# A change to a kernel

A Trainium2 kernel in Tile. Each change is traced through the code before it is run; then its result is given, and at the end why.

## The inputs

From the reference program:

~~~python
D_MODEL = 1024
BATCH = 1
SEQ = 1024
DEPTH = 1
CHUNK = 64
N_ATTN_HEADS = 8
HEAD_DIM = 64
ATTN_WIDTH = N_ATTN_HEADS * HEAD_DIM
CONV_GROUPS = 8
CONV_WIDTH_CH = 512
CONV_K = 3
Q_BLOCK = 128
FFN_HIDDEN = int(math.ceil(8 * D_MODEL / 3 / 256) * 256)
RMS_EPS = 1e-6
_COLS = [ATTN_WIDTH, ATTN_WIDTH, ATTN_WIDTH, N_ATTN_HEADS,
         CONV_WIDTH_CH, CONV_WIDTH_CH, CONV_WIDTH_CH,
         D_MODEL, D_MODEL]
IN_COLS = sum(_COLS)
_SPLITS = list(np.cumsum(_COLS)[:-1])
kernel_name = "hybrid_shortconv_fox_sandwich_block"
_drawn_inputs = setup_inputs
def setup_inputs(seed: int = 0) -> dict:
    key = jax.random.key(seed)
    ks = jax.random.split(key, 12)
    f32 = jnp.float32
    def nrm(k, shape, fan_in):
        return jax.random.normal(k, shape, f32) * (fan_in ** -0.5)
    def gain(k):
        return 1.0 + 0.05 * jax.random.normal(k, (DEPTH, D_MODEL), f32)
    return {
        "x": jax.random.normal(ks[0], (BATCH, SEQ, D_MODEL), f32),
        "norm_mix_pre": gain(ks[1]),
        "norm_mix_post": gain(ks[2]),
        "w_in": nrm(ks[3], (DEPTH, D_MODEL, IN_COLS), D_MODEL),
        "b_f": 2.0 + 0.5 * jax.random.normal(ks[4], (DEPTH, N_ATTN_HEADS), f32),
        "conv_w": nrm(ks[5], (DEPTH, CONV_K, CONV_WIDTH_CH), CONV_K),
        "w_branch": nrm(ks[6], (DEPTH, 2, ATTN_WIDTH, D_MODEL), ATTN_WIDTH),
        "w_out": nrm(ks[7], (DEPTH, D_MODEL, D_MODEL), D_MODEL),
        "norm_ffn_pre": gain(ks[8]),
        "norm_ffn_post": gain(ks[9]),
        "w_gate_up": nrm(ks[10], (DEPTH, D_MODEL, 2 * FFN_HIDDEN), D_MODEL),
        "w_down": nrm(ks[11], (DEPTH, FFN_HIDDEN, D_MODEL), FFN_HIDDEN),
    }
def setup_inputs(seed=0):
    import zlib
    import numpy as np
    out = dict(_drawn_inputs(seed))
    spreads = {}
    factors = {}
    for name, (base, spread) in spreads.items():
        noise = np.random.default_rng([zlib.crc32(name.encode()), seed]).standard_normal(out[name].shape)
        drawn = base * np.exp(spread * noise) if base else spread * noise
        out[name] = __import__('jax').numpy.asarray(drawn.astype(out[name].dtype))
    for name, factor in factors.items():
        out[name] = (out[name] * factor).astype(out[name].dtype)
    return out
~~~

## The kernel

This version passes the check below. Parts that the changes do not touch are left out, as marked.

~~~python
from collections import defaultdict, deque
from contextlib import ExitStack
from types import SimpleNamespace
import concourse.bass as bass
import concourse.tile as tile
from concourse import mybir
from concourse.masks import make_identity, make_upper_triangular
from concourse._compat import with_exitstack
F32 = mybir.dt.float32
F32R = mybir.dt.float32r
AF = mybir.ActivationFunctionType
ALU = mybir.AluOpType
PSUM = bass.MemoryType.PSUM
DRAM = bass.MemoryType.DRAM
P = 128
S = 1024
D = 1024
KT = D // P
ST = S // P
NC = 512
H = 8
# ... lines 22 to 27 left out
EPS = 1e-6
ROOT = 1.0 / 32
# ... lines 30 to 33 left out
VF = AW + H
# ... lines 35 to 38 left out
def block_kernel(
# ... lines 40 to 42 left out
    norm_mix_pre: bass.AP,
    norm_mix_post: bass.AP,
    w_in: bass.AP,
    b_f: bass.AP,
# ... lines 47 to 54 left out
):
    n1, n2 = slice(0, NC), slice(NC, S)
    engines = ("tensor", "vector", "scalar", "gpsimd", "sync")
    strict = [()]
    class InOrder:
        def __init__(self, name):
            self.name, self.engine = name, getattr(bass_nc, name)
        def __getattr__(self, name):
            def call(*args, **kw):
                ins = getattr(self.engine, name)(*args, **kw)
                if self.name in strict[0] and ins is not None:
# ... lines 66 to 78 left out
    def pool(name, bufs=1, side="left", space=None):
        kw = dict(name=name, bufs=bufs)
        if space is not DRAM:
            kw["reuse_waits"] = "tile"
        if space is not None:
            kw["space"] = space
        else:
            kw["side"] = side
        stack = ExitStack()
        ctx.callback(stack.close)
        return stack.enter_context(tc.tile_pool(**kw)), stack.close
    def f32(ap):
        return ap.bitcast(F32)
# ... lines 92 to 95 left out
    def mul(o, a, b):
        nc.vector.tensor_tensor(o, a, b, op=ALU.mult)
    def copy(o, a):
        nc.scalar.activation(o, a, AF.Copy)
    def split(hi, lo, src):
        copy(hi, src)
        sub(lo, src, f32(hi))
    def mm3(ps, a, b, start, stop, **kw):
        ah, al = a
        bh, bl = b
        nc.tensor.matmul(ps, ah, bh, start=start, stop=False, **kw)
        nc.tensor.matmul(ps, ah, bl, start=False, stop=False, **kw)
        nc.tensor.matmul(ps, al, bh, start=False, stop=stop, **kw)
    cpool, _ = pool("const")
    stat, _ = pool("stat", 4, side="right")
    dpool, _ = pool("dram", space=DRAM)
    c_dram = dpool.tile([H, S], F32, name="c_dram")
    v_dram = dpool.tile([S, AW], F32, name="v_dram")
    x2_dram = dpool.tile([S, D], F32, name="x2_dram")
    qk_dram = [dpool.tile([2, P, S], F32, name=f"qk_dram{j}") for j in range(4)]
    ya_dram = [dpool.tile([P, S], F32, name=f"ya_dram{m}") for m in range(4)]
    a_dram = {
        o: [dpool.tile([2, P, NC], F32, name=f"a_dram{o}{g}") for g in range(NG)]
        for o in ("A11", "A12", "A22", "S1", "S2", "S3", "S4")
    }
    pre_dram = [dpool.tile([2, P, NC], F32, name=f"pre_dram{f}") for f in range(NPRE)]
    ri_dram = [dpool.tile([2, S], F32, name=f"ri_dram{j}") for j in range(4)]
    wt_dram = [dpool.tile([2, 4, P, 2, NC], F32, name=f"wt_dram{n}") for n in range(2)]
    w22_dram = dpool.tile([2, 4, P, NC], F32, name="w22_dram")
    sg_dram = [dpool.tile([2, P, S], F32, name=f"sg_dram{d}") for d in range(8)]
    cw = cpool.tile([P, 3, 4], F32, name="cw")
    bf = cpool.tile([P, H], F32, name="bf")
    ff = cpool.tile([P, ST, H], F32, name="ff")
    gcol = cpool.tile([P, KT], F32, name="gcol")
    ident = cpool.tile([P, P], F32, name="ident")
    make_identity(bass_nc, ident)
# ... lines 132 to 138 stand in the diff
    power = stat.tile([P, 8], F32, name="power", bufs=1)
    nc.gpsimd.memset(power, -0.5)
    pad(stat, 112, "pad_s")
    def bcast_row(row, p, **kw):
        g = p.tile([P, row.shape[-1]], F32, **kw)
        nc.sync.dma_start(g, row.partition_broadcast(P))
        return g
    def st_tile(name, w=1):
        return stat.tile([P, w], F32, tag=name, name=name)
    def rms_scale(ms, plus=EPS, tile_=st_tile, w=1, between=None):
        va = ms
        if plus is not None:
            va = tile_("va", w)
            nc.gpsimd.tensor_scalar(va, ms, plus, None, op0=ALU.add)
        r1 = tile_("r1", w)
        nc.gpsimd.tensor_tensor(r1, va, power[:, :w], op=ALU.pow)
        if between:
            between()
        return r1
    def with_eps(o, a, b):
        nc.vector.scalar_tensor_tensor(o, a, EPS, b, op0=ALU.add, op1=ALU.add)
    zp, z_close = pool("z", side="right")
    def z_tile(name, dt=F32, w=S):
        return zp.tile([P, S], dt, tag="z", name=name, bufs=2)[:, :w]
    h_pool, h_close = pool("h1", side="right")
    def h_pair(name, shape):
        return [h_pool.tile(shape, F32R, name=f"{name}{t}") for t in "hl"]
    hB11 = h_pair("hB11", [P, 4, NC])
    hT12 = h_pair("hT12", [P, 2, 4, NC])
    hB21 = h_pair("hB21", [P, 4, NC])
    hT34 = h_pair("hT34", [P, 2, 4, NC])
    hB22 = h_pair("hB22", [P, 4, NC])
    ax, ax_close = pool("ax", side="right")
# ... lines 172 to 182 stand in the diff
        return ap.tile([P, NC + P], F32, tag="b12", name="b12", bufs=2)
    def load_wv():
        k = len(wrs)
        if k < 4:
            wr = ax.tile([P, VF], F32, tag="wr", name="wr", bufs=4)
        else:
            wr = b12_tile()[:, :VF] if k < 6 else z_tile("wr", w=VF)
# ... lines 190 to 206 stand in the diff
        return av.tile([P, VF], F32, tag="vs", name="vs", bufs=2)
# ... lines 208 to 215 stand in the diff
        for _ in range(n):
            nc.tensor.matmul(
# ... lines 218 to 228 stand in the diff
        sub(wvl[:, k, :], wrs[k], f32(wvh[:, k, :]))
    def norm_sum(st):
        xt = xq.popleft()
        hn = ap.tile([P, D], F32, tag="hn", name="hn", bufs=2)
        ssq = st_tile("ssq")
        nc.scalar.activation(hn, xt, AF.Square, scale=ROOT, accum_out=ssq)
        return xt, hn, ssq
    def norm_rest(st, xt, hn, rs):
        nc.vector.scalar_tensor_tensor(hn, xt, rs, gm, op0=ALU.mult, op1=ALU.mult)
        if st + 3 < ST:
            xq.append(load_x(st + 3))
        return hn
# ... lines 241 to 264 stand in the diff
        def high(self, q):
# ... lines 266 to 274 stand in the diff
                hh, hl = (t[:, :, ss] for t in hb_)
                split(hh, hl, tps[q])
                ops.append((hh, hl))
            def rest():
                for q in range(2):
                    copy(hraw[:, 4 * q : 4 * q + 4, ss], tps[q])
            return ops, rest
        b12 = b12_tile()[:, :NC].rearrange("p (a b) -> p a b", b=P)
        b12h = ap.tile([P, 4, P], F32R, tag="b12h", name="b12h", bufs=2)
        b12l = ap.tile([P, 4, P], F32R, tag="b12l", name="b12l", bufs=2)
        split(b12h, b12l, tps[0])
        bot = [t[:, :, ss] for t in hB22]
        split(*bot, tps[1])
        copy(b12, tps[0])
        def rest():
            t12, t34 = (
                z_tile(n).rearrange("p (t k s) -> p t k s", t=2, k=4) for n in ("t12", "t34")
            )
            sub(t12[:, 0], b12, hraw[:, 0:4, ss])
            sub(t12[:, 1], tps[1], t12[:, 0])
            sub(t34[:, 0], tps[1], b12)
            sub(t34[:, 1], hraw[:, 4:8, ss], t12[:, 1])
            split(*(t[:, :, :, ss] for t in hT12), t12)
            split(*(t[:, :, :, ss] for t in hT34), t34)
        return [(b12h, b12l), bot], rest
    hv = VF // 2
    class Parts:
        def __init__(self, ops):
            self.ops, self.seen = ops, 0
            self.pv = psa.tile([P, 2, NC], F32, tag="pv", name="pv", bufs=2)
        def run(self, what, *ks):
            a, w = {"hh": (0, wvh), "lh": (1, wvh), "hl": (0, wvl)}[what]
            for k in ks:
                self.seen += 1
                for n in range(2):
                    nc.tensor.matmul(
                        self.pv[:, n, :hv], self.ops[k // 4][a][:, k % 4, :],
                        w[:, k, n * hv : (n + 1) * hv],
                        start=self.seen == 1, stop=self.seen == 3 * KT,
                    )
    def v_tile(st, ops):
        pv = psa.tile([P, 2, NC], F32, tag="pv", name="pv", bufs=2)
        for k in range(KT):
            src = ops[k // 4]
            for n in range(2):
                cs = slice(n * hv, (n + 1) * hv)
                mm3(
                    pv[:, n, :hv],
                    (src[0][:, k % 4, :], src[1][:, k % 4, :]),
                    (wvh[:, k, cs], wvl[:, k, cs]),
                    k == 0,
                    k == KT - 1,
# ... lines 327 to 444 stand in the diff
        if st + 1 < ST:
            cur = turn(st + 1, hn)
        if st + 2 < ST:
            hn = norm(st + 2)
        if st + 3 == ST:
            ax_close()
            w0, w0_close = pool("w0", side="right")
            def w0_tile(tag, dt=F32R):
                return w0.tile([P, KT, P], dt, tag=tag, name=tag, bufs=1)
            r0, h0, l0 = w0_tile("r0", F32), w0_tile("h0"), w0_tile("l0")
            nc.sync.dma_start(r0, win[:, C_Q : C_Q + P].rearrange("(k p) m -> p k m", p=P))
            split(h0, l0, r0)
        if st > 2:
            v_tile(st, ops)
            rest()
        else:
            v2 = Parts(ops)
            for q in range(2):
# ... lines 463 to 468 stand in the diff
    wpool, _ = pool("w")
    def flat(t):
        return t.rearrange("p a b -> p (a b)")
    def kblk(t):
        return t.rearrange("p (a b) -> p a b", b=P)
    def wtile(tag, bufs, dt=F32, shape=(P, KT, P)):
        return wpool.tile(list(shape), dt, tag=tag, name=tag, bufs=bufs)
    def raw_t():
        return wtile("raw", 3)
    def hi_t():
        return wtile("hi", 4, F32R)
    def lo_t():
        return wtile("lo", 3, F32R)
    def s4_t():
        return wtile("s4", 1, F32, (P, 4, P))
    def s4h_t():
        return wtile("s4h", 2, F32R, (P, 4, P))
    def s4l_t():
        return wtile("s4l", 2, F32R, (P, 4, P))
    def kmaj(src):
        return src.rearrange("(k p) m -> p k m", p=P)
    LO, UP = slice(0, 4), slice(4, 8)
    def prep_first(src1, there=None):
        if there is None:
# ... lines 493 to 495 left out
            split(h1, l1, r1)
        else:
            r1, h1, l1 = there
        return dict(A11=(h1[:, LO], l1[:, LO]), A12=(h1[:, UP], l1[:, UP])), r1
    def rest_steps(src2, r1):
# ... lines 501 to 505 left out
        s2, s3 = sx[:, LO], sx[:, UP]
# ... lines 507 to 509 left out
        sub(s2, s1, a11)
        s4 = s4_t()
        sub(s4, a12, s2)
        yield
        hx, lx = hi_t(), lo_t()
        split(hx, lx, sx)
        yield
        h2, l2 = hi_t(), lo_t()
        split(h2, l2, r2)
        yield
        h4, l4 = s4h_t(), s4l_t()
        split(h4, l4, s4)
        yield dict(
# ... lines 523 to 526 left out
    def prep_rest(src2, r1):
# ... lines 528 to 531 left out
        s2, s3 = sx[:, LO], sx[:, UP]
# ... lines 533 to 535 left out
        sub(s2, s1, a11)
        hx, lx = hi_t(), lo_t()
        split(hx, lx, sx)
        h2, l2 = hi_t(), lo_t()
        split(h2, l2, r2)
        s4 = s4_t()
        sub(s4, a12, s2)
        h4, l4 = s4h_t(), s4l_t()
        split(h4, l4, s4)
        return dict(
# ... lines 546 to 556 left out
    def bank(psp, name):
        return psp.tile([P, NC], F32, tag="mm", name=name)
    def prod(ps, w, b, first):
        (ah, al), (bh, bl) = w, b
        kw = {} if first else dict(skip_group_check=True)
        for k in range(4):
            mm3(
# ... lines 564 to 568 left out
                **kw,
# ... lines 570 to 572 left out
    def strassen_first(w, hb, psp, tmp):
# ... lines 574 to 576 left out
        copy(p1, b1)
        prod(b1, w["A12"], hb[B21], False)
        return b1, p1
    def strassen(w, hb, psp, tmp, p1=None, steps=None):
        def add_(*args):
            if steps is None:
# ... lines 583 to 588 left out
        if p1 is None:
# ... lines 590 to 592 left out
            copy(p1, b1)
# ... lines 594 to 600 left out
        if b1 is not None:
# ... lines 602 to 610 left out
    def wo_steps(k):
        both = []
        for tag, row in (("r0", k), ("l0", k + 4)):
            t = w0_tile(tag, F32)
            nc.sync.dma_start(flat(t), wout_d[row * P : (row + 1) * P, :])
            both.append(flat(t).rearrange("p (a b) -> p a b", a=2))
        yield
        a, b = both
# ... lines 619 to 629 left out
        for n, t in enumerate(both):
            yield
            h = flat(w0_tile("h0")).rearrange("p (a b) -> p a b", a=2)
            copy(h, t)
# ... lines 634 to 639 left out
    class Pairs:
        def __init__(self, srcs, prep=None):
            self.srcs = deque(srcs)
            self.q = deque()
            self.prep = prep or prep_pair
        def fill(self, n):
            while self.srcs and len(self.q) < n:
                self.q.append(self.prep(*self.srcs.popleft()))
        def get(self, n=2):
            self.fill(n)
            return self.q.popleft()
        def later(self):
            src1, src2 = self.srcs.popleft()
# ... lines 653 to 666 left out
    pad(t0_, 32, "pad_t")
# ... lines 668 to 680 left out
    def forget_sums():
# ... lines 682 to 686 left out
        nc.vector.scalar_tensor_tensor(na, ff, -1.0, ff, op0=ALU.mult, op1=ALU.min)
# ... lines 688 to 704 left out
        for st in range(1, ST):
            add(pre[:, st, :], pre[:, st - 1, :], logf[:, st - 1, :])
        return logf, pre
    def forget_store(logf, pre):
        cps = bank(psm, "cps")[:, : ST * H].rearrange("p (s h) -> p s h", s=ST)
        nc.tensor.matmul(cps, tri, logf, start=True, stop=False)
        nc.tensor.matmul(cps, ones, pre, start=False, stop=True)
        nc.vector.tensor_copy(cs_, cps.rearrange("p s h -> p h s"))
        ctp = bank(psm, "ctp")[:, :P]
        nc.tensor.transpose(ctp[: H * ST, :], cs_.rearrange("p h s -> p (h s)"), ident)
# ... lines 715 to 717 left out
    def cb_of(j, e, again=False):
        key = j, e, again
        if key not in cbs:
            if j % 2 and not again:
                cbs[key] = t1.tile([P, S], F32, tag="cb", name="cb", bufs=2)
            else:
                cbs[key] = rows4[:, e]
            nc.sync.dma_start(cbs[key], c_dram[2 * j + e].partition_broadcast(P))
        return cbs[key]
    cbs, qks, stacks, vs_, rsums = {}, {}, {}, {}, {}
    def k_load(j):
        kl = flat(lo_t()) if j % 2 else z_tile("kl", F32R)
        nc.sync.dma_start(f32(kl), qk_dram[j][1])
        qks[j] = [None, kl]
    def q_load(j):
        qks[j][0] = flat(raw_t()) if j else z_tile("q0")
# ... lines 734 to 736 left out
    def split_q(j, c):
        qq, (qh, ql, _, _) = qks[j][0], stacks[j]
        nc.scalar.activation(qh[:, c], qq[:, c], AF.Copy, scale=-0.125)
        return lambda: nc.vector.scalar_tensor_tensor(
            ql[:, c], qq[:, c], -0.125, f32(qh[:, c]), op0=ALU.mult, op1=ALU.subtract
        )
    def split_k(j, c):
        _, _, kh, kl = stacks[j]
        copy(kh[:, c], f32(kl[:, c]))
        if c.stop == S:
            return lambda: sub(kl, f32(kl), f32(kh))
    def load_v(j):
        if j:
            t = t1.tile([P, ST, P], F32, tag="v", name="v", bufs=2)
        else:
            t = z_tile("v0").rearrange("p (s c) -> p s c", c=P)
# ... lines 753 to 758 left out
    def qk_joined(j, i, s):
        qh, ql, kh, kl = stacks[j]
        sps_ = [pss.tile([P, 2, NC], F32, tag="S", name="sp", bufs=2) for _ in range(2)]
        both = [x.rearrange("p b k -> p (b k)") for x in sps_]
        w, n = (s + 1) * P, (i + 1) * P
        for x, o, k0, k1 in ((s, 0, 0, w), (i, w, 0, NC - w), (i, w, NC - w, n)):
            qi = slice(x * P, (x + 1) * P)
            for m, (q_, k_) in enumerate(((qh, kh), (qh, kl), (ql, kh))):
                for e in range(2):
                    r = slice(e * HD, (e + 1) * HD)
                    nc.tensor.matmul(
                        both[e][:, o + k0 : o + k1], q_[r, qi], k_[r, k0:k1],
                        start=(m == 0), stop=(m == 2),
                    )
        return [x[:, w : w + n] for x in both], [x[:, :w] for x in both]
    def qk(j, i):
# ... lines 775 to 778 left out
        parts = [(0, n // 2), (n // 2, n)] if wide else [(0, n)]
        qi = slice(i * P, (i + 1) * P)
        for b, (k0, k1) in enumerate(parts):
            for x, (q_, k_) in enumerate(((qh, kh), (qh, kl), (ql, kh))):
                for e in range(2):
                    r = slice(e * HD, (e + 1) * HD)
# ... lines 785 to 802 left out
    def mask_of(t, i):
        j = steps[t][0]
        if j < 3 and i < 2:
            for e in range(2):
# ... lines 807 to 809 left out
                b = slice(i * P, (i + 1) * P)
# ... lines 811 to 815 left out
    def p_tile(t, e):
        if (t, e) not in ps_:
            if t == 1:
                ps_[t, e] = flat(wtile("sx", 1) if e else raw_t())
            else:
                ps_[t, e] = (
                    t1.tile([P, S], F32, tag="p", name="pt", bufs=2) if t % 2 else rows4[:, 2 + e]
# ... lines 823 to 827 left out
    def row_max(t, i, e):
# ... lines 829 to 832 left out
        pt, nm = p_cols(t, i, e), st_tile("nm")
# ... lines 834 to 837 left out
        nc.vector.tensor_tensor_reduce(
            *args, 1.0, 3e38, op0=ALU.add, op1=ALU.min, accum_out=nm
        )
        nms[t, i, e] = nm
    def expo(t, i, e):
        c = e * ST + i
        pt = p_cols(t, i, e)
        nc.scalar.activation(
            pt, pt, AF.Exp, bias=nms.pop((t, i, e)), scale=-1.0,
            accum_out=rsums[steps[t][0]][:, c : c + 1],
        )
    def turn_bank(t, e, half, engine):
# ... lines 850 to 853 left out
        if (t, e) not in ptTs:
            ptTs[t, e] = (
                t1.tile([P, ST, P], F32, tag="pT", name="ptT", bufs=4)
# ... lines 857 to 859 left out
        if (t, e, half) == (NU - 1, 1, 0):
            tps = kblk(pst.tile([P, NC], F32, tag="mb", name="tps"))
        else:
            tps = pss.tile([P, 4, P], F32, tag="T", name="tps", bufs=2)
        for k in ks:
            nc.tensor.transpose(
                tps[:, k - ks[0], :], ps_[t, e][:, k * P : (k + 1) * P], ident
            )
        o, a = ptTs[t, e][:, ks[0] : ks[-1] + 1, :], tps[:, : len(ks), :]
        def drain():
            if engine == "ACT":
                copy(o, a)
# ... lines 872 to 887 left out
    def last_pair(w):
# ... lines 889 to 892 left out
        all_ = slice(0, S)
        mask_of(0, 7)
        nc.scalar.activation(warm, ones[:, 0:1], AF.Exp)
        pr(ma, "A11", B11, True)
        copy(c21, ma)
# ... lines 898 to 936 left out
    h1b = [hB11, hB21, hB22]
    for hh, hl in (hT12, hT34):
        h1b += [(hh[:, b], hl[:, b]) for b in range(2)]
    for ij, (kind, j, _, _) in enumerate(jobs):
# ... lines 941 to 944 left out
        if ij < 2:
            if ij == 0:
# ... lines 947 to 952 left out
                firsts = []
                for n, (w, _) in enumerate(heads):
# ... lines 955 to 959 left out
                    copy(p1, b1)
# ... lines 961 to 963 left out
                    firsts.append((c11, p1, b2))
                next(rest0)
                rest0 = next(rest0)
                for c11, p1, b2 in firsts:
# ... lines 968 to 970 left out
            (w, r1), (c11, p1, _) = heads[ij], firsts[ij]
            w = {**w, **(prep_rest(wcols(jobs[ij][3]), r1) if ij else rest0)}
            if ij == 1:
                pairs.q.append(pairs.prep(*pairs.srcs.popleft()))
# ... lines 975 to 993 left out
        if kind == "qk":
            so = c11
            if ij > 1:
                so = pp.tile([P, NC], F32, tag="so", name="so")
                copy(so, c11)
            for r, c, t in ((0, n1, so), (0, n2, c12), (1, n1, c21), (1, n2, c22)):
                nc.gpsimd.dma_start(qk_dram[j][r, :, c], t)
        elif kind == "z":
            zt = z_tile("zt")
            mul(zt[:, n1], c21, c11)
            mul(zt[:, n2], c12, c22)
            zts[j] = zt
        elif kind == "gb":
            for m, parts in ((j, (c11, c12)), (j + 1, (c21, c22))):
                zt = zts.pop(m)
                for n in range(2):
                    o = n * NC
                    ot = pp.tile([P, NC], F32, tag="so", name="ot")
                    nc.scalar.activation(
                        ot, zt[:, o : o + NC], AF.Copy, scale=cw[:, 2, m : m + 1]
                    )
                    for t in (1, 0):
                        lag = 2 - t
                        c = slice(0 if n else lag, NC)
                        nc.vector.scalar_tensor_tensor(
                            ot[:, c], zt[:, o + c.start - lag : o + NC - lag],
                            cw[:, t, m : m + 1], ot[:, c], op0=ALU.mult, op1=ALU.add,
                        )
                    mul(ot, ot, parts[n])
                    nc.gpsimd.dma_start(ya_dram[m][:, o : o + NC], ot)
        else:
# ... lines 1025 to 1031 left out
            for r, c, t in ((0, n1, so), (0, n2, c12), (1, n1, c21), (1, n2, c22)):
# ... lines 1033 to 1037 left out
    um = um_pool.tile([P, KT, S], F32, name="um")
# ... lines 1039 to 1042 left out
    def halves_of(n, name="y"):
        return [
            yq.tile([P, 4, NC], F32R, tag=f"y{t}{n}", name=f"{name}{t}{n}", bufs=1) for t in "hl"
# ... lines 1046 to 1049 left out
    t1, t1_close = pool("att1")
    for _ in range(2):
        t1.tile([P, S], F32, tag="p", name="pt", bufs=2)
    strict[0] = engines
    yas = {}
    def load_ya(n, m):
# ... lines 1056 to 1058 left out
        for x in range(2):
            nc.sync.dma_start(yr[:, x], ya_dram[m + x][:, (n1, n2)[n]])
            yas[n, m + x] = yr[:, x]
    def halve(hi, lo, src):
        copy(hi, src)
        return lambda: sub(lo, src, f32(hi))
    def split_ya(n, m):
        yh, yl = ya2[n]
        return halve(yh[:, m, :], yl[:, m, :], yas.pop((n, m)))
# ... lines 1068 to 1073 left out
    def load_sg(d):
        for n, ns in enumerate((n1, n2)):
            sgs[d, n] = sg_tile()
            nc.sync.dma_start(sgs[d, n], sg_dram[d][0][:, ns])
    def split_wa(d):
        wh, wl = s4h_t(), s4l_t()
        r, was[d] = was[d], (wh, wl)
        return halve(wh, wl, r)
    def branch_a(d, n, psp, tag):
        ns = (n1, n2)[n]
# ... lines 1084 to 1087 left out
        wh, wl = was[d]
        for k in range(4):
            mm3(
                ps, (wh[:, k, :], wl[:, k, :]), (ya2[n][0][:, k, :], ya2[n][1][:, k, :]),
# ... lines 1092 to 1102 left out
    def inverse(j, part=None):
        n = ST if part is None else ST // 2
        o = (part or 0) * n
        invs[j] = st_tile("ri", 2 * ST)[:, : 2 * n].rearrange("p (e i) -> p e i", e=2)
# ... lines 1107 to 1109 left out
    def inverse_rows(j, psp, tag, bufs=1, part=None):
        n = ST if part is None else ST // 2
        o = slice((part or 0) * n * P, ((part or 0) + 1) * n * P)
        tr = psp.tile([P, 4, P], F32, tag=tag, name="tr", bufs=bufs)[: 2 * n, 0, :]
        nc.tensor.transpose(tr, invs[j].rearrange("p e i -> p (e i)"), ident)
        def drain():
            rT = t1.tile([2 * ST, P], F32, tag="rT", name="rT", bufs=2)[: 2 * n]
# ... lines 1117 to 1121 left out
            rb = tp_.tile([P, S], F32, tag="rb", name="rb", bufs=1)[:, : n * P]
            for e in range(2):
                nc.sync.dma_start(
                    rb[e * HD : (e + 1) * HD, :], ri_dram[j][e, o].partition_broadcast(HD)
                )
            if part is None:
                rbs[j, 0], rbs[j, 1] = rb[:, n1], rb[:, n2]
            else:
                rbs[j, part] = rb
        return drain
    po = [None]
    def pv_pair(t):
# ... lines 1134 to 1137 left out
        for i in rows_:
# ... lines 1139 to 1151 left out
            if i in end:
                parts = [(i, 0, 4)]
                if j < 3:
                    parts = [(1, 0, 4)] if i else [(5, 0, 3), (0, 3, 1)]
                for i0, a0, m in parts:
                    o = yb[:, j, i0 * P : (i0 + m) * P].rearrange("p (a b) -> p a b", a=m)
                    copies.append((o, po[0][:, a0 : a0 + m, :]))
        return lambda: [copy(*c) for c in copies]
    def divide(j, n):
        ns = (n1, n2)[n]
# ... lines 1162 to 1176 left out
    def split_wb(k):
        wbh.append(flat(hi_t()))
        wbl.append(z_tile("wbl", F32R) if k == 1 else flat(lo_t()))
# ... lines 1180 to 1183 left out
    for j, parts in (
        (1, ((2, "k", n1), (2, "k", n2), (3, "q", n2), (5, "q", n1))),
        (2, ((7, "k", n1), (8, "k", n2), (8, "q", n2), (10, "q", n1))),
        (3, ((12, "k", n1), (13, "q", n1), (13, "k", n2), (15, "q", n2))),
    ):
        cuts[parts[0][0]].append(do(qk_tiles, j))
        for t, what, c in parts:
# ... lines 1191 to 1195 left out
    for d, t in enumerate((5, 7, 10, 12, 14, 17, 20, 22)):
        cuts[t].append(do(split_wa, d))
    for k, t in enumerate((17, 19, 21, 22)):
# ... lines 1199 to 1203 left out
    for d, t in enumerate((2, 5, 7, 10, 12, 14, 17, 20)):
        at[t].append(do(load_wa, d))
    for d, t in enumerate((3, 5, 9, 11, 13, 15, 18, 21)):
# ... lines 1207 to 1211 left out
    for t, (j, part) in rows.items():
        at[t - 1].append(do(inverse, j, part))
        for n in range(2) if part is None else ():
# ... lines 1215 to 1219 left out
    for t in range(2, NU + 2):
        turned = None
# ... lines 1222 to 1226 left out
        if t == NU:
            early = [m for m in (next(fill) for _ in range(units.pop(t))) if m]
        if 5 < t <= NU:
            po_copy = pv_pair(t - 2)
        if t in rows:
            turned = inverse_rows(rows[t][0], pst, "mb", part=rows[t][1])
# ... lines 1233 to 1242 left out
        if turned:
            turned()
# ... lines 1245 to 1254 left out
        lows = [f for f in (g() for g in cuts.pop(t, ())) if f]
        muls = [m for m in (next(fill, None) for _ in range(units.get(t, 0))) if m]
        if t > NU:
            drain = inverse_rows(3, pss, "T", 2, 1)
            while lows:
                lows.pop(0)()
# ... lines 1261 to 1278 left out
        for f in lows + muls + at.pop(t, []):
            f()
    assert not at and not cuts and next(fill, None) is None, (at, cuts)
# ... lines 1282 to 1287 left out
    def yb_split(n, ks):
        ns = (n1, n2)[n]
        for k in ks:
            split(yb2[n][0][:, k, :], yb2[n][1][:, k, :], yb[:, k, ns])
    for m in branch_a(KT - 1, 0, psm, "mm"):
        pass
    for n in range(2):
        nc.scalar.activation(sgs[KT - 1, n], sgs[KT - 1, n], AF.Sigmoid)
    m()
    yb2 = [halves_of(0)]
    for m in branch_a(KT - 2, 1, psm, "mm"):
# ... lines 1299 to 1301 left out
    for m in branch_a(KT - 1, 1, psm, "mm"):
# ... lines 1303 to 1311 left out
    def wide_op(p, name, n=1):
        shape = [P, 4, NC] if n == 1 else [P, n, 4, NC]
        return [p.tile(shape, F32R, tag=f"{name}{t}", name=f"{name}{t}", bufs=1) for t in "hl"]
    def load_sum(op, n, x):
        for t, o in enumerate(op):
# ... lines 1317 to 1322 left out
    for t, o in enumerate(w22):
        nc.gpsimd.dma_start(f32(o), w22_dram[t].rearrange("k p c -> p k c"))
    def load_wo(row, c):
        wr = raw_t().rearrange("p a b -> p (a b)").rearrange("p (a b) -> p a b", a=2)
        nc.sync.dma_start(
            wr, wout_d[row * P : (row + 2) * P, c].rearrange("(k p) c -> p k c", p=P)
        )
        return wr
    def um_of(p):
        s0, s1 = (slice((2 * p + t) * P, (2 * p + t + 1) * P) for t in range(2))
        return um[:, :, s0], um[:, :, s1]
    def halves(hi, lo, src):
        copy(hi, src)
        return lambda: sub(lo, src, f32(hi))
    def um_first(p, tiles):
        h1, l1 = tiles()
        return (
            dict(A11=(h1[:, LO], l1[:, LO]), A12=(h1[:, UP], l1[:, UP])),
# ... lines 1341 to 1349 left out
    def um_x(sx, tiles):
        hx, lx = tiles()
        return dict(S2=(hx[:, LO], lx[:, LO]), S3=(hx[:, UP], lx[:, UP])), halves(hx, lx, sx)
    def um_2(p):
        h2, l2 = hi_t(), lo_t()
        return (
            dict(S1=(h2[:, LO], l2[:, LO]), A22=(h2[:, UP], l2[:, UP])),
            halves(h2, l2, um_of(p)[1]),
        )
    def um_4(p, sx):
# ... lines 1360 to 1362 left out
        return dict(S4=(h4, l4)), halves(h4, l4, s4)
# ... lines 1364 to 1366 left out
    def um_ops0():
        w, low = um_first(0, from_raw)
        low()
        ops0.update(w)
        sx = um_sums(0)
        w, low = um_x(sx, lambda: (raw_t().bitcast(F32R), lo_t()))
# ... lines 1373 to 1377 left out
        return low, low2, low4
    for n in range(2):
        ns = slice(n * NC, (n + 1) * NC)
        for d in range(KT):
            ds_ = slice(d * P, (d + 1) * P)
            sg = sg_tile()
            nc.sync.dma_start(sg, sg_dram[d][1, :, ns])
            if d == KT - 1:
# ... lines 1386 to 1388 left out
            ps = psm.tile([P, NC], F32, tag="mm", name="pbb")
# ... lines 1390 to 1397 left out
            if n == 0 and d < 4:
                op, half = (w11, w21)[d // 2], slice(d % 2 * 2, d % 2 * 2 + 2)
                split(
                    op[0][:, half], op[1][:, half],
                    load_wo(d * 2, n1),
# ... lines 1403 to 1413 left out
    for t, (o, q) in enumerate(zip(w4, (nc.sync, nc.gpsimd))):
# ... lines 1415 to 1421 left out
    for low in lows:
        low()
    class Rows:
        def __init__(self, p):
            self.p = p
            self.s2 = es_tile("s2", 4)
            self.c, self.hn = {}, {}
        def square(self, t, n, c):
            nc.scalar.activation(
                um_of(self.p)[0][:, LO], kblk(c), AF.Square, scale=ROOT,
                accum_out=self.s2[:, 2 * n + t : 2 * n + t + 1],
            )
            self.c[t, n] = c
        def scale(self, between=None):
            ssq = es_tile("ssq")
            with_eps(ssq, self.s2[:, 0:2], self.s2[:, 2:4])
            self.rs = rms_scale(ssq, None, es_tile, 2, between)
        def load_g(self):
            self.gpo = flat(raw_t() if self.p < 3 else wtile("sx", 1))
            nc.sync.dma_start(self.gpo, norm_mix_post[0].partition_broadcast(P))
# ... lines 1442 to 1444 left out
        def load_x(self, tiles):
            self.x = tiles
            for t, x in enumerate(tiles):
                nc.sync.dma_start(x, kblk(x2d[self.rows(t), :]))
        def rows(self, t):
            return slice((2 * self.p + t) * P, (2 * self.p + t + 1) * P)
        def residual(self, *ts):
            if 0 in ts:
                self.x2 = [z_tile("x2") for _ in range(2)]
            for t in ts:
                for n, ns in enumerate((n1, n2)):
                    nc.vector.scalar_tensor_tensor(
                        self.x2[t][:, ns], self.c[t, n], self.rs[:, t : t + 1],
                        self.gpo[:, ns], op0=ALU.mult, op1=ALU.mult,
                    )
                    if self.x[t] is None:
# ... lines 1461 to 1463 left out
                if self.x[t] is not None:
                    add(kblk(self.x2[t]), kblk(self.x2[t]), self.x[t])
        def squares(self, *ts):
            if not self.hn:
                self.ssq = es_tile("ssq")
            for t in ts:
                nc.gpsimd.dma_start(x2_dram[self.rows(t), :], self.x2[t])
                self.hn[t] = flat(raw_t())
                nc.scalar.activation(
                    self.hn[t], self.x2[t], AF.Square, scale=ROOT,
                    accum_out=self.ssq[:, t : t + 1],
                )
        def normed(self, between=None):
            rs = self.rs = rms_scale(self.ssq, EPS, es_tile, 2, between)
            return lambda: [
                nc.scalar.activation(self.hn[t], self.x2[t], AF.Copy, scale=rs[:, t : t + 1])
                for t in range(2)
            ]
        def turn(self):
            both = slice(2 * self.p * P, (2 * self.p + 2) * P)
            for q in range(4):
                tp = psm.tile([P, 2, 2 * P], F32, tag="mm", name="tp")
                for k in range(2):
                    for t in range(2):
                        nc.tensor.transpose(
                            tp[:, k, t * P : (t + 1) * P],
                            self.hn[t][:, (2 * q + k) * P : (2 * q + k + 1) * P], ident,
                        )
                for k in range(2):
                    kt = 2 * q + k
                    nc.scalar.activation(
                        um[:, kt, both], tp[:, k, :], AF.Copy, scale=gcol[:, kt : kt + 1]
                    )
# ... lines 1497 to 1499 left out
    def f_load(f):
        if f in (5, 6):
            fw[f] = [(s4h_t if f == 5 else s4l_t)() for _ in range(2)]
            for n, t in enumerate(fw[f]):
# ... lines 1504 to 1509 left out
    def f_halves(f):
        r = fw[f]
        h, l = hi_t(), lo_t()
        if f in (5, 6):
            lows = [halves(h[:, c], l[:, c], f32(x)) for c, x in zip((LO, UP), r)]
            low = lambda: [x() for x in lows]
        else:
            low = halves(h, l, r)
        fw[f] = dict(A11=(h[:, LO], l[:, LO]), A12=(h[:, UP], l[:, UP]))
        return low
    def f_a(f):
# ... lines 1521 to 1523 left out
        copy(p1, b1)
        nc.gpsimd.dma_start(pre_dram[f][0], p1)
        fw[f]["b1"] = b1
    def f_b(f):
        w = fw.pop(f)
        prod(w["b1"], w["A12"], hb[B21], False)
        c11 = t_(fp, "c12" if f + 1 < NPRE else "c22")
        copy(c11, w["b1"])
# ... lines 1532 to 1535 left out
    def hb_split(n):
        op = wide_op(wo_pool, ("w11", "w21")[n])
        hb.append(op)
        lows = [
            halves(*(t[:, k : k + 2] for t in op), um[:, 4 * n + k : 4 * n + k + 2, n1])
            for k in (0, 2)
        ]
        def low():
            for x in lows:
                x()
        return low
    w = ops0
    prev = None
    for p in range(4):
# ... lines 1550 to 1554 left out
        copy(p1, b1)
# ... lines 1556 to 1582 left out
        if not more:
            here.load_x([
                wo_pool.tile([P, 2 * KT, 2 * P], F32, tag=f"w12{t}", name="xt", bufs=1)[:, :KT, :P]
# ... lines 1586 to 1646 left out
        for low in lows:
            low()
        yield
        for low in late:
# ... lines 1651 to 1729 left out
    def y_sums(k):
        y1, y2 = y_slot(2 * k), y_slot(2 * k + 1)
        u = um[:, 4 * (k % 2) + 2 : 4 * (k % 2) + 4, :].rearrange("p a (b c) -> p (a b) c", b=2)
        ops = dict(A11=y1[:, n1], A12=y2[:, n1], A22=y2[:, n2])
# ... lines 1734 to 1742 left out
    for f in range(NF):
# ... lines 1744 to 1768 left out
        if f == NF - 2:
            ra, rb = pairs_of(raw_t()), pairs_of(raw_t())
# ... lines 1771 to 1790 left out
    def g_tile(tag, bufs, dt=F32):
# ... lines 1792 to 1837 left out
    def prep_down(a, b, g):
# ... lines 1839 to 1842 left out
        rb, then = moving(b, g)
# ... lines 1844 to 1862 left out
    def down(acc, ops, k, sl, start, stop, first):
        (ah, al), (bh, bl) = ops
        ss = slice(sl * P, (sl + 1) * P)
        kw = {} if first else dict(skip_group_check=True)
# ... lines 1867 to 1870 left out
    def product(acc, first, done, tail=1, between=None):
        for g in range(NG - tail):
            ops = get_down()
# ... lines 1874 to 1895 left out
    def square(c, key, sl):
        junk = gp.tile([P, NC], F32, tag="junk", name="junk", bufs=2)
        nc.scalar.activation(junk, c, AF.Square, scale=ROOT, accum_out=sums[key][:, sl : sl + 1])
# ... lines 1899 to 1901 left out
    def load_x2(tile_):
        xt = gp.tile([P, D], F32, tag="x2", name="x2t", bufs=4)
# ... lines 1904 to 1909 left out
    rs0, xts0 = [], []
# ... lines 1911 to 1915 left out
            with_eps(sums["both"], sums["c11"], sums["c12"])
# ... lines 1917 to 1924 left out
    def last(sl):
        square(xb[sl], "c21", sl)
        one = slice(sl, sl + 1)
        rs = rms_scale(
            sums["c21"][:, one], sums["rest"][:, one],
            between=lambda: mul(p1[sl], xb[sl], gfo[:, n1]),
# ... lines 1931 to 1940 left out
    product(
        zb, False, to(c12, copy, zb),
        between=lambda sl: sq_scale(c11[sl], c11[sl], "c11", sl),
    )
    product(xb, False, to(c12, add, c12, xb))
    product(xb, False, to(c22, add, c22, xb), between=rows_0)
# ... lines 1947 to 1981 left out
~~~

## The check

Each version is built for the chip and then run in the instruction-level simulator with its race detector on. The run must end, and the outputs must be finite and agree with the reference within bounds. A version can fail by a data race, a semaphore race, a deadlock, NaN or inf, wrong values, a read of memory that it has not written, or a refusal by the build. The simulator fills memory that was never written with NaN and refuses most reads of bytes that still belong to an earlier tile. Tile gives a tile its slot at its first write; tiles of one tag take their slots in the order in which the code first writes them, while other ready work may be reordered; a deadlock over slots is found when the kernel is built. The race detector takes semaphore waits and drains, with what follows from them, as order. Queue order serves between TensorE's matmuls and transposes, except in the row-tile case below; on another engine it does not order a compute instruction's write after an earlier compute instruction's read, whatever the distance. It also counts as data races, when nothing orders them, two engines on one PSUM bank and 32-partition quadrant, reads included; two matmuls from different row tiles of one tiling mode into one bank and quadrant; and two Pool instructions in which different Q7 cores both read or both write the same 16 partitions, the cores being counted from each operand's start partition. A wait on an engine's compute instruction covers its earlier compute instructions. Most reads of SBUF or PSUM bytes last written under another tensor's name are refused, padding included.

## Change 1, to the kernel above

~~~diff
--- before.py
+++ after.py
@@ -132,7 +132,6 @@
     tri = cpool.tile([P, P], F32, name="tri")
     make_upper_triangular(bass_nc, tri)
     ones = cpool.tile([P, P], F32, name="ones")
-    nc.vector.memset(ones, 1.0)
     mask = cpool.tile([P, P], F32, name="mask")
     def pad(p, columns, name):
         p.tile([P, columns], F32, name=name, bufs=1)
@@ -172,11 +171,13 @@
     ap, ap_close = pool("a")
     av, av_close = pool("av")
     psa, psa_close = pool("psa", 4, space=PSUM)
-    def load_x(st):
+    def load_x(st, between=None):
         xt = ax.tile([P, D], F32, tag="x", name="xt", bufs=3)
         rows = x2d[st * P : (st + 1) * P, :]
-        for c in (n1, n2) if st == 0 else (slice(0, D),):
+        for c in (n1, n2) if between else (slice(0, D),):
             nc.sync.dma_start(xt[:, c], rows[:, c])
+            if between and c is n1:
+                between()
         return xt
     wrs = []
     def b12_tile():
@@ -190,17 +191,18 @@
         nc.sync.dma_start(wr, win[k * P : (k + 1) * P, C_V : C_V + VF])
         wrs.append(wr)
     strict[0] = engines
+    zero = ap.tile([P, 4, P], F32R, tag="b12h", name="zero", bufs=2)
+    nc.vector.memset(f32(zero), 0.0)
+    nc.vector.memset(ones, 1.0)
     gm = ax.tile([P, D], F32, name="gm")
     g8 = gm[:KT, :P]
-    xq = deque([load_x(0)])
-    nc.sync.dma_start(g8, norm_mix_pre[0].rearrange("(k p) -> k p", p=P))
-    xq.append(load_x(1))
-    for k in range(8):
+    nc.scalar.dma_start(g8, norm_mix_pre[0].rearrange("(k p) -> k p", p=P))
+    xts = [load_x(0, load_wv), load_x(1)]
+    for k in range(7):
         load_wv()
-        if k == 4:
-            xq.append(load_x(2))
+    xq = deque([load_x(2)])
     warm = st_tile("warm")
-    nc.scalar.activation(warm, ones[:, 0:1], AF.Square)
+    nc.scalar.activation(warm, f32(zero)[:, 0, 0:1], AF.Square)
     wvh = av.tile([P, KT, VF], F32R, name="wvh")
     wvl = av.tile([P, KT, VF], F32R, name="wvl")
     def vs_tile():
@@ -208,8 +210,6 @@
     for _ in range(2):
         vs_tile()
     spin = psa.tile([P, 2, NC], F32, tag="pv", name="spin", bufs=2)
-    zero = ap.tile([P, 4, P], F32R, tag="b12h", name="zero", bufs=2)
-    nc.vector.memset(f32(zero), 0.0)
     sub(mask, tri, ident)
     nc.vector.tensor_scalar(mask, mask, BIG, None, op0=ALU.mult)
     def spins(n):
@@ -218,11 +218,8 @@
                 spin[:, 0, :], zero[:, 0, :], zero.rearrange("p a b -> p (a b)"),
                 start=True, stop=True,
             )
-    spins(7)
+    spins(4)
     gps = psa.tile([P, 4, P], F32, tag="mm", name="gps")[:, 0, :KT]
-    nc.tensor.transpose(gps, g8, ident[:KT, :KT])
-    nc.sync.dma_start(gm, norm_mix_pre[0].partition_broadcast(P))
-    spins(3)
     def wv_high(k):
         copy(wvh[:, k, :], wrs[k])
     def wv_low(k):
@@ -241,24 +238,24 @@
     def norm(st):
         xt, hn, ssq = norm_sum(st)
         return norm_rest(st, xt, hn, rms_scale(ssq))
-    def turned(hn):
-        tps = []
-        for q in range(2):
-            tp = psa.tile([P, 4, P], F32, tag="mm", name="tp")
-            for k in range(4):
-                kt = 4 * q + k
-                nc.tensor.transpose(tp[:, k, :], hn[:, kt * P : (kt + 1) * P], ident)
-            tps.append(tp)
-        return tps
+    def flat_(t):
+        return t.rearrange("p a b -> p (a b)")
+    def turned(hn, q):
+        tp = psa.tile([P, 4, P], F32, tag="mm", name="tp")
+        for k in range(4):
+            kt = 4 * q + k
+            nc.tensor.transpose(tp[:, k, :], hn[:, kt * P : (kt + 1) * P], ident)
+        return tp
     hraw = av.tile([P, KT, NC], F32, name="hraw")
-    class Scaled:
+    class First:
         def __init__(self, st):
             self.ss = slice(st * P, (st + 1) * P)
             self.ops = [tuple(t[:, :, self.ss] for t in b) for b in (hB11, hB21)]
+            self.tps, self.xt = {}, xts[st]
         def raw(self, q):
             return hraw[:, 4 * q : 4 * q + 4, self.ss]
-        def turn(self, hn):
-            self.tps = turned(hn)
+        def turn(self, q):
+            self.tps[q] = turned(self.xt, q)
         def scale(self, q):
             g = gcol[:, 4 * q : 4 * q + 4].unsqueeze(2).broadcast_to([P, 4, P])
             mul(self.raw(q), self.tps[q], g)
@@ -266,9 +263,16 @@
             copy(self.ops[q][0], self.raw(q))
         def low(self, q):
             sub(self.ops[q][1], self.raw(q), f32(self.ops[q][0]))
+        def square(self):
+            self.ssq = st_tile("ssq")
+            nc.scalar.activation(
+                self.xt, self.xt, AF.Square, scale=ROOT, accum_out=self.ssq
+            )
+        def root(self):
+            self.rs = rms_scale(self.ssq)
     def turn(st, hn):
         ss = slice(st % 4 * P, (st % 4 + 1) * P)
-        tps = turned(hn)
+        tps = [turned(hn, q) for q in range(2)]
         if st < 4:
             ops = []
             for q, hb_ in enumerate((hB11, hB21)):
@@ -327,118 +331,86 @@
                 )
         v_out(st, pv)
     flast = []
-    def v_out(st, pv):
+    def v_out(st, pv, **kw):
         vs = vs_tile()
-        copy(vs.rearrange("p (n c) -> p n c", n=2), pv[:, :, :hv])
+        nc.scalar.activation(
+            vs.rearrange("p (n c) -> p n c", n=2), pv[:, :, :hv], AF.Copy, **kw
+        )
         nc.gpsimd.dma_start(v_dram[st * P : (st + 1) * P, :], vs[:, :AW])
         flast.append((st, vs))
         if st:
             for t, x in flast:
                 add(ff[:, t, :], x[:, AW:VF], bf)
             flast.clear()
-    xt = xq.popleft()
-    hn = ap.tile([P, D], F32, tag="hn", name="hn", bufs=2)
-    s2, part = st_tile("s2", 2), st_tile("nm")
-    for n, c in enumerate((n1, n2)):
-        nc.scalar.activation(
-            hn[:, c], xt[:, c], AF.Square, scale=ROOT, accum_out=s2[:, n : n + 1]
-        )
-        if n == 0:
-            nc.vector.tensor_scalar(part, s2[:, 0:1], EPS, None, op0=ALU.add)
-    rs0 = rms_scale(s2[:, 1:2], part)
-    nc.vector.tensor_scalar(hn[:, n1], xt[:, n1], rs0, None, op0=ALU.mult)
-    nc.scalar.activation(hn[:, n2], xt[:, n2], AF.Identity, scale=rs0)
+    firsts = [First(t) for t in range(2)]
+    later, norms = {}, {}
+    def square(t):
+        if t < 2:
+            firsts[t].square()
+        else:
+            later[t] = norm_sum(t)
+        if t == 0:
+            nc.sync.dma_start(gm, norm_mix_pre[0].partition_broadcast(P))
+            xq.append(load_x(3))
+        if t == 1:
+            xq.append(load_x(4))
+    def root(t):
+        if t < 2:
+            firsts[t].root()
+        else:
+            norms[t] = rms_scale(later[t][2])
+    def step(o):
+        n = int(o[-1])
+        if o[:2] in ("wh", "wl", "sq", "pw"):
+            return dict(wh=wv_high, wl=wv_low, sq=square, pw=root)[o[:2]](n)
+        if o[0] == "x":
+            return firsts[int(o[1])].turn(n)
+        if o[0] == "p":
+            return parts[int(o[3])].run(o[1:3], n)
+        getattr(firsts[int(o[1])], dict(s="scale", h="high", l="low")[o[0]])(n)
+    def steps_(row):
+        for o in row.split():
+            step(o)
+    firsts[0].turn(0)
+    nc.tensor.transpose(gps, g8, ident[:KT, :KT])
+    spins(1)
     nc.vector.tensor_copy(gcol, gps)
-    xq.append(load_x(3))
-    t0, t1 = Scaled(0), Scaled(1)
-    t0.turn(hn)
-    spins(4)
-    xt1, hn1, ssq1 = norm_sum(1)
-    wv_high(0)
-    t0.scale(0)
-    t0.high(0)
-    def between():
-        t0.scale(1)
-        t0.low(0)
-    rs1 = rms_scale(ssq1, between=between)
-    v0, v1 = Parts(t0.ops), Parts(t1.ops)
-    v0.run("hh", 0)
-    spins(1)
-    wv_high(1)
-    v0.run("hh", 1)
-    v0.run("lh", 0, 1)
-    t0.high(1)
-    nc.vector.tensor_scalar(hn1[:, n1], xt1[:, n1], rs1, None, op0=ALU.mult)
-    nc.scalar.activation(hn1[:, n2], xt1[:, n2], AF.Identity, scale=rs1)
-    xq.append(load_x(4))
-    spins(1)
-    t1.turn(hn1)
-    wv_low(0)
-    wv_high(2)
-    v0.run("hh", 2)
-    v0.run("lh", 2)
-    v0.run("hl", 0)
-    wv_high(3)
-    t0.low(1)
-    v0.run("hh", 3)
-    v0.run("lh", 3)
-    wv_high(4)
-    t1.scale(0)
-    t1.high(0)
-    wv_low(1)
-    v0.run("hh", 4)
-    v0.run("lh", 4)
-    v0.run("hl", 1)
-    wv_high(5)
-    t1.low(0)
-    t1.scale(1)
-    v1.run("hh", *range(4))
-    v1.run("lh", *range(4))
-    wv_high(6)
-    wv_low(2)
-    t1.high(1)
-    v1.run("hl", 0, 1)
-    t1.low(1)
-    wv_high(7)
-    wv_low(3)
-    for k in (2,):
-        v0.run("hl", k)
-        v1.run("hl", k)
-    v0.run("hh", 5)
-    v0.run("lh", 5)
-    xt2, hn, ssq2 = norm_sum(2)
-    v0.run("hl", 3)
-    v1.run("hl", 3)
-    wv_low(4)
-    v0.run("hh", 6)
-    v0.run("lh", 6)
-    sum3 = norm_sum(3)
-    def between():
-        for k in (5, 6, 7):
-            wv_low(k)
-    rs2 = rms_scale(ssq2, between=between)
-    v1.run("hh", 4, 5)
-    v1.run("lh", 4, 5)
-    v0.run("hl", 4)
-    v1.run("hl", 4)
-    norm_rest(2, xt2, hn, rs2)
-    v0.run("hh", 7)
-    v0.run("lh", 7)
-    v1.run("hh", 6)
-    v1.run("lh", 6)
-    v0.run("hl", 5, 6, 7)
-    rs3 = rms_scale(sum3[2])
-    v_out(0, v0.pv)
-    v1.run("hh", 7)
-    v1.run("lh", 7)
-    v1.run("hl", 5, 6)
-    cur = turn(2, hn)
-    v1.run("hl", 7)
+    parts = [Parts(f.ops) for f in firsts]
+    steps_(
+        "s00 wh0 h00 x01 wl0 phh00 s01 phl00 l00 h01 x10 plh00 s10 wh1 x11 l01 h10 "
+        "phh01 plh01 wl1 wh2 phh10 phl10 phh11 wh3 l10 phl01 phl11 s11 phh02 plh02 phh12 "
+        "wl2 h11 plh10 plh11 wl3 plh12 wh4 phh03 plh03 wh5 l11 phh13 plh13 sq0 phl02 wl4 "
+        "phl12 phh04 wl5 plh04 phl03 wh6 pw0 phl13 phh14 sq2 phh05 wl6 plh05 phh15 plh14 "
+        "plh15 wh7 pw2 phl04 phl14 phh06 plh06 sq3"
+    )
+    hn = norm_rest(2, *later[2][:2], norms[2])
+    steps_("phh16 plh16 phl05 phl15 phh07 sq1 pw3 wl7 pw1")
+    later[2] = turn(2, hn)
+    hn = norm_rest(3, *later[3][:2], norms[3])
+    steps_("plh07 phl06 phl07")
+    v_out(0, parts[0].pv, scale=firsts[0].rs)
+    steps_("phh17 plh17 phl16 phl17")
+    v_out(1, parts[1].pv, scale=firsts[1].rs)
+    cur = later[2]
     strict[0] = ("vector", "scalar", "gpsimd")
     nc.gpsimd.dma_start(bf, b_f[0].partition_broadcast(P))
-    hn = norm_rest(3, *sum3[:2], rs3)
-    v_out(1, v1.pv)
     cur[1]()
+    def settle():
+        z = z_tile("rs")
+        dg = z[:, : 2 * P].rearrange("p (t c) -> p t c", t=2)
+        rb = z[:, 2 * P : 4 * P]
+        for t, f in enumerate(firsts):
+            nc.gpsimd.tensor_scalar(dg[:, t, :], ident, f.rs, None, op0=ALU.mult)
+        rp = psa.tile([P, 4, P], F32, tag="mm", name="rp")[:, :2, :]
+        nc.tensor.matmul(flat_(rp), ones, flat_(dg), start=True, stop=True)
+        copy(rb, flat_(rp))
+        both = slice(0, 2 * P)
+        for q, (hh, hl) in enumerate((hB11, hB21)):
+            raw = hraw[:, 4 * q : 4 * q + 4, both]
+            nc.gpsimd.tensor_tensor(
+                raw, raw, rb.unsqueeze(1).broadcast_to([P, 4, 2 * P]), op=ALU.mult
+            )
+            split(hh[:, :, both], hl[:, :, both], raw)
     strict[0] = ()
     for st in range(2, ST):
         ops, rest = cur
@@ -463,6 +435,7 @@
                 for what in ("hh", "hl", "lh"):
                     v2.run(what, *range(4 * q, 4 * q + 4))
             v_out(2, v2.pv)
+            settle()
     av_close()
     ap_close()
     psa_close()
~~~

### Trace

1. The diff, hunk by hunk.
   - `ones` loses its early memset.
   - `load_x` takes `between`, called after the first half.
   - Start-up: `zero` (tag `b12h`) and `ones` are now memset under strict order. `g8` goes on the scalar queue. `xts` holds x0 and x1, `xq` holds x2, and `load_wv` runs inside `load_x(0)` plus seven times. `warm` reads `zero`.
   - `spins(7)`, the `gps` transpose, the `gm` broadcast and `spins(3)` become `spins(4)`, with the transpose and `gm` load later.
   - `turned(hn, q)` makes one `mm` bank. `First` replaces `Scaled`, turns raw x, and has `square` and `root`.
   - `v_out` takes a scale. The start-up schedule becomes strings run by `step`. The `bf` DMA now stands after `v_out(1, ...)`. `settle` is new: tags `z` and `mm`, `hraw`, `hB11`, `hB21`.
   - `settle()` is called after `v_out(2, v2.pv)`.

2. `ones` and `zero`. Does anything read `ones` before the new memset? The printed lines between the two places define helpers, pools, tiles and `power` and memset `zero`; none of them reads `ones`. The first readers are `settle` and later `forget_store`. `warm` reads `f32(zero)[:, 0, 0:1]`, memset a few lines earlier. `zero` takes one of two `b12h` slots, and its next tag mates come at tile 4. Closed.

3. Weight loads. `load_x(0, load_wv)` makes k=0, then `for k in range(7)` makes k=1..7, so there are 8 entries. k=0..3 use the four `wr` buffers, 4 and 5 use `b12`, 6 and 7 use `z`. The counts match the tags.

4. PSUM. `mm` has 4 banks and `pv` has 2 x 2 banks, 8 in all. First writes in `mm`: x00, gps, x01, x10, x11. The fifth takes the bank of gps, whose only reader is `tensor_copy(gcol, gps)`, issued before. Tile 2 takes the banks of x00 (read by `s00`) and x01 (read by `s01`). Tile 3 takes those of x10 and x11. `rp` then needs a bank of tile 2, freed by `cur[1]()`. In `pv`: spin, parts 0, then parts 1 in the slot of spin after `spins(1)`. No cycle appears.

5. The step strings. `phh00` has `o[:2]` = "ph", which is not "pw", so it goes to `parts[0].run("hh", 0)`. Each part gets hh, lh and hl for k=0..7, 24 calls, matching `stop=self.seen == 3 * KT`. Operands precede use: `phh00` follows `wh0 h00`, `plh00` follows `l00`, `plh10` follows `l10`, `phh14` follows `h11`, and `phl07` follows `wl7`. `x00 x01` precede `sq0` and `x10 x11` precede `sq1`, so the in-place Square does not spoil the transposes. Closed.

6. Arithmetic of tiles 0 and 1. The operands are x times g. `v_out` multiplies row t by `rs`, one value per partition, which is the token, so v and f come out as before. `pw0` and `pw1` precede the two `v_out` calls.

7. `v_out` again, for what it reads. With st=0 it appends to `flast` and stops. With st=1, `if st:` is true, and the loop runs `add(ff[:, t, :], x[:, AW:VF], bf)` for t=0 and 1. Who has written `bf`? The tile is made by `bf = cpool.tile([P, H], F32, name="bf")`. The one printed write is `nc.gpsimd.dma_start(bf, b_f[0].partition_broadcast(P))`. Before the change that DMA stood above `v_out(1, v1.pv)`. After it, the order is `v_out(1, parts[1].pv, scale=firsts[1].rs)`, `cur = later[2]`, `strict[0] = (...)`, and only then the `bf` DMA.

8. Could another write cover `bf`? The lines from the tile's creation to `v_out(1)` write `cw`, `ident`, `tri`, `ones`, `power`, `gm`, `gcol`, `zero` and `mask` where printed. The left-out lines inside that stretch are none, since those marked as standing in the diff are all shown there or only define functions. Could the scheduler move the DMA ahead of the add? Dependencies are taken from the traced access order: the add is a read first, the DMA a later write, so the edge is write-after-read and holds the DMA behind the add. The add therefore reads [128, 8] fp32 that nobody has written. This happens on every schedule.

9. The `x` queue. `xq` = [x2]. `sq0` appends x3, `sq2` pops x2 and `sq3` pops x3, leaving []. `norm_rest(2, ...)` has `if st + 3 < ST: xq.append(load_x(st + 3))`, which appends x5. Only then does the second string reach `sq1`, which appends x4. `norm_rest(3)` appends x6, giving [x5, x4, x6]. In the loop at st=2, `norm(4)` does `xq.popleft()` and takes x5 as tile 4, while `norm(5)` takes x4. Tokens 512..639 and 640..767 are exchanged in h, while `Rows` reads the residual by true row. This is a second fault, in values. On slots: x3 follows `sq0`, x5 can take x2's slot, and x4 can take x1's after `sq1`. No wait points back.

10. `settle`. `dg` is diag(rs) for two tiles, so ones.T @ dg puts rs of each token on all partitions. `rb` is [P, 256], broadcast over 4 k blocks. Pool touches only SBUF here; ScalarE reads `rp`. The Pool `tensor_tensor` rewrites columns 0..255 before `turn(4)` reads `hraw` in iteration 3. `z_tile("rs")` waits for `wr` 6, last read by `wl6`, already issued.

11. The `r1` tag has 4 buffers: pw0, pw2, pw3, pw1, then `norm(4)` asks for a fifth before `settle` reads the rs of tiles 0 and 1. Would that be a cycle? Slots come from a free pool as tiles are released, and the r1 of tile 2 was last read by `norm_rest(2)`. It is free, so this closes.

12. Weighing. Two faults are certain on every schedule. The unwritten `bf` is read at `v_out(1)`, during start-up. The exchange of x4 and x5 would show only in the final comparison. The first is met earlier, and a read of never-written bytes is reported as such before any value is compared. The forecast is that the version fails by reading `bf` before its load.

Verdict before the run: it reads memory that it has not written, or goes out of bounds (chance of passing: 2 in 100).

### Result

The version read memory that it had not written, or went out of bounds.

~~~text
RuntimeError: Attempt to read data for sbuf tensor bf_142 (id: 7) accessed memory that's uninitialized
~~~

## Trying a fix

Steps 7 and 8 found it: the message's `bf_142` is the `bf` tile, read by the adds in `v_out(1, ...)` before its only printed load. The load must stand ahead of that call. Step 9's exchange of tiles 4 and 5 in `xq` is mended too, since it would surface next as wrong values.

~~~diff
--- before.py
+++ after.py
@@ -354,5 +354,5 @@
             xq.append(load_x(3))
         if t == 1:
-            xq.append(load_x(4))
+            xq.appendleft(load_x(4))
     def root(t):
         if t < 2:
@@ -391,8 +391,8 @@
     v_out(0, parts[0].pv, scale=firsts[0].rs)
     steps_("phh17 plh17 phl16 phl17")
+    nc.gpsimd.dma_start(bf, b_f[0].partition_broadcast(P))
     v_out(1, parts[1].pv, scale=firsts[1].rs)
     cur = later[2]
     strict[0] = ("vector", "scalar", "gpsimd")
-    nc.gpsimd.dma_start(bf, b_f[0].partition_broadcast(P))
     cur[1]()
     def settle():
~~~

The adds become reads after the traced write of `bf`, so they wait for it. At `sq1` the queue holds only x5, so `appendleft` gives x4, x5, and `norm_rest(3, ...)` adds x6; `norm(4)` and `norm(5)` then take their own rows. The order of the x loads stays as built. The DMA stays under the strict order, with nothing waiting back on it. The remaining risk is a hidden fault in `settle` or its left-out surroundings. Chance of passing: 85 in 100.

The patched version passed the check.

The pass confirms that `bf` is loaded before its readers, which cures the fault. It does not show that `appendleft` was needed, since neither hunk ran alone, though the recount of `xq` supports it. The patch keeps the rest of the change, puts x4 at the front of `xq` with `appendleft`, and moves the load above `v_out(1, ...)`, whose adds are the first readers of `bf`. The patched version was not run on a chip.

## Why change 1 failed

The deciding rule is the check's: a VectorE instruction's read of never-written SBUF bytes is refused. The reversed order comes from the code, and Tile, which takes dependencies from the traced accesses, cannot turn it round. Before the change the load stood above `v_out(1, v1.pv)`, which protected the read.

The second fault follows from the code too: `popleft` takes tiles by place, so the queue must be in tile order.

A chip would be harmed by the first as well: it would add whatever those SBUF bytes held to the forget-gate logits of tokens 0 to 255.

The trace in hindsight. The forecast was right. Steps 7 and 8 decided it.

Step 10 is false in "before `turn(4)` reads `hraw` in iteration 3": for tile 4 `hraw` is read inside `rest()`, which runs at st=4; the required order still holds. Step 8 lists `cw` among the tiles written, but no printed line writes `cw`.

The second fault, in step 9, recounts correctly: [x5, x4, x6], so `norm(4)` would take x5. No run showed it as wrong values, because the first fault came earlier and the patched version mends both.

Step 9's slots for x4 and x5, and step 11's "Slots come from a free pool", rested on the allocator's behaviour. The patched version keeps the order of the x loads and of the `r1` tiles and built without deadlock, which settles both doubts for this order.

To carry over. When a start-up schedule is rewritten and a load stays below the rewritten block, find the first call that reads the loaded tile, through helpers that defer work such as `flast`, and check that the load is traced before it.
